# A change to a kernel

A Trainium2 kernel in Tile. Each change is traced through the code before it is run; then its result is given, and at the end why.

## The inputs

From the reference program:

~~~python
D_MODEL = 2048
BATCH = 1
SEQ = 1024
DEPTH = 1
PLE_DIM = 256
D_MIX = D_MODEL
D_GLA = D_MIX // 2
D_SB = D_MIX - D_GLA
GLA_HEADS = 4
GLA_DK = (D_GLA // 2) // GLA_HEADS
GLA_DV = D_GLA // GLA_HEADS
GLA_GATE_RANK = 16
GLA_TAU = 16.0
GLA_CHUNK = 64
SB_HEADS = 8
SB_DH = D_SB // SB_HEADS
SB_BLOCK = 128
EPS = 1e-6
GLA_QK = GLA_HEADS * GLA_DK
SPLITS = [GLA_QK, GLA_QK, D_GLA, D_GLA, GLA_GATE_RANK, D_SB, D_SB, D_SB, D_SB]
D_IN = sum(SPLITS)
kernel_name = "hybrid_gla_stickbreaking_parallel_heads"
_drawn_inputs = setup_inputs
def setup_inputs(seed: int = 0) -> dict:
    key = jax.random.key(seed)
    ks = jax.random.split(key, 12)
    f32 = jnp.float32
    x = jax.random.normal(ks[0], (BATCH, SEQ, D_MODEL), f32)
    p = jax.random.normal(ks[1], (DEPTH, BATCH, SEQ, PLE_DIM), f32)
    g_pre = 1.0 + 0.02 * jax.random.normal(ks[2], (DEPTH, D_MODEL), f32)
    w_in = jax.random.normal(ks[3], (DEPTH, D_MODEL, D_IN), f32) * D_MODEL ** -0.5
    w_a2 = jax.random.normal(ks[4], (DEPTH, GLA_GATE_RANK, GLA_QK), f32) * GLA_GATE_RANK ** -0.5
    b_a = 0.1 * jax.random.normal(ks[5], (DEPTH, GLA_QK), f32)
    g_gla_head = 1.0 + 0.02 * jax.random.normal(ks[6], (DEPTH, GLA_DV), f32)
    w_out = jax.random.normal(ks[7], (DEPTH, D_MIX, D_MODEL), f32) * D_MIX ** -0.5
    g_post = 1.0 + 0.02 * jax.random.normal(ks[8], (DEPTH, D_MODEL), f32)
    w_ple_gate = jax.random.normal(ks[9], (DEPTH, D_MODEL, D_MODEL), f32) * D_MODEL ** -0.5
    b_ple_gate = 0.02 * jax.random.normal(ks[10], (DEPTH, D_MODEL), f32)
    w_ple_proj = jax.random.normal(ks[11], (DEPTH, PLE_DIM, D_MODEL), f32) * PLE_DIM ** -0.5
    return {"x": x, "p": p, "g_pre": g_pre, "w_in": w_in, "w_a2": w_a2, "b_a": b_a,
            "g_gla_head": g_gla_head, "w_out": w_out, "g_post": g_post,
            "w_ple_gate": w_ple_gate, "b_ple_gate": b_ple_gate, "w_ple_proj": w_ple_proj}
def setup_inputs(seed=0):
    import zlib
    import numpy as np
    out = dict(_drawn_inputs(seed))
    spreads = {}
    factors = {}
    for name, (base, spread) in spreads.items():
        noise = np.random.default_rng([zlib.crc32(name.encode()), seed]).standard_normal(out[name].shape)
        drawn = base * np.exp(spread * noise) if base else spread * noise
        out[name] = __import__('jax').numpy.asarray(drawn.astype(out[name].dtype))
    for name, factor in factors.items():
        out[name] = (out[name] * factor).astype(out[name].dtype)
    return out
~~~

## The kernel

This version passes the check below. Parts that the changes do not touch are left out, as marked.

~~~python
from collections import deque
import functools
import heapq
import itertools
import numpy as np
import concourse.bass as bass
from concourse import mybir
from concourse._compat import with_exitstack
F32 = mybir.dt.float32
F32R = mybir.dt.float32r
U8 = mybir.dt.uint8
U16 = mybir.dt.uint16
QT = 256
AF = mybir.ActivationFunctionType
ALU = mybir.AluOpType
P = 128
D = 2048
T = 1024
HT = 512
KT = D // P
HALVES = (0, 1)
GLA_HEADS = 4
SB_HEADS = 8
DK = 128
TAU = 16.0
EPS = 1e-6
PLE = 256
LEVELS = (64, 32, 16, 8, 4, 2, 1)
OFF_GQ, OFF_GK, OFF_GV, OFF_GG, OFF_LR = 0, 512, 1024, 2048, 3072
OFF_SQ, OFF_SK, OFF_SV, OFF_SG = 3088, 4112, 5136, 6160
def unit_offsets():
    offs = []
    for h in range(GLA_HEADS):
        offs += [OFF_GK + P * h, OFF_GQ + P * h, OFF_GV + 2 * P * h, OFF_GV + 2 * P * h + P]
    for h in range(SB_HEADS):
        offs += [OFF_SK + P * h, OFF_SQ + P * h, OFF_SV + P * h]
    return offs
RATE_GLA = 1.0
W0, W1, WG, WO = 5, 5, (5, 5, 3), 2
RATE_SB = 0.9
W3 = 4
V_MID, V_END, VW = ("X", "X"), ("E", "E"), 3
L1, L2, PERIOD = 8, 8, 5
W = 2 * HT
KP = KT // 2
LAG = 10
RATE_BG = 0.5
RATE_TAIL = 1.1
LAST_11 = 4
PACE_QKV, PACE_TAIL = 15, 4
@with_exitstack
def layer(ctx, tc, xT, w_in, w_gate, w_lr, w_a2, b_a, g_pre, g_head, w_out, g_post,
          w_g, b_g, w_p, pT, ident, masks, sel_in, out):
    nc = tc.nc
    V, A, G, PE = nc.vector, nc.scalar, nc.gpsimd, nc.tensor
    dma = nc.sync.dma_start
    dma2 = nc.sync.dma_start
    const = ctx.enter_context(tc.tile_pool(name="const", bufs=1))
    def gap(pool, n):
        pool.tile([P, n // 4], F32, name=f"gap{len(gaps)}")
        gaps.append(n)
    gaps = []
    gap(const, 128)
    act = ctx.enter_context(tc.tile_pool(name="act", bufs=1))
    top = ctx.enter_context(tc.tile_pool(name="top", bufs=1, side="right"))
    gap(top, 224)
    w_open = tc.tile_pool(name="w", bufs=4, side="right")
    wpool = w_open.__enter__()
    dram = ctx.enter_context(tc.tile_pool(name="dram", bufs=1, space=bass.MemoryType.DRAM))
    psum = ctx.enter_context(tc.tile_pool(name="psum", bufs=1, space=bass.MemoryType.PSUM))
    serial = [0]
    def nm(base):
        serial[0] += 1
        return f"{base}_{serial[0]}"
    def ps(tag):
        bufs = {"dn": 4, "z": 2, "t": 1, "o": 1}[tag]
        return psum.tile([P, HT], F32, tag=tag, name=nm(tag), bufs=bufs)
    def load_const(ap, dt=F32):
        t = const.tile(list(ap.shape), dt, name=nm("c"))
        dma(t, ap)
        return t
    def mm(o, lhsT, rhs, start, stop):
        PE.matmul(o, lhsT, rhs, start=start, stop=stop)
    def f(t):
        return t.bitcast(F32)
    A.preload_act_table_set("natural_log_exp_and_others")
    gpre_s = const.tile(list(g_pre.shape), F32, name=nm("c"))
    G.dma_start(gpre_s, g_pre)
    gap(const, 192)
    ones_r = const.tile([P, P], F32R, name="ones_r")
    def split(hi, lo, src, eng=None):
        A.activation(hi, src, AF.Copy)
        (eng or V).tensor_tensor(lo, src, f(hi), op=ALU.subtract)
    def raw_tile():
        return wpool.tile([P, HT], F32, tag="raw", name=nm("raw"), bufs=2)
    new_raw = [raw_tile]
    turn_raw = [0]
    lo_eng = [V]
    def wload(src):
        n = src.shape[-1]
        with tc.high_priority(offset=700):
            raw = new_raw[turn_raw[0] % len(new_raw)]()
            turn_raw[0] += 1
            hi = wpool.tile([P, HT], F32R, tag="hi", name=nm("hi"))
            lo = wpool.tile([P, HT], F32R, tag="lo", name=nm("lo"))
            dma(raw[:, :n], src)
            split(hi[:, :n], lo[:, :n], raw[:, :n], lo_eng[turn_raw[0] % len(lo_eng)])
        return hi, lo
    def act_wide(hf, kp):
        return (act.tile([P, W], F32R, tag=f"h{hf}_{kp}", name=nm("ah")),
                act.tile([P, W], F32R, tag=f"l{hf}_{kp}", name=nm("al")))
    def part(t, k):
        return t[:, (k % 2) * HT:(k % 2 + 1) * HT]
    def front(t):
        return t[:, :QT]
    def back(t):
        return t[:, QT:][:, ::-1]
    def mixed(out, a, b, fn):
        fn(out[:, :QT], front(a), front(b))
        fn(out[:, QT:], back(a), back(b))
    def times(out, a, b):
        V.tensor_tensor(out, a, b, op=ALU.mult)
    def parts(pairs):
        return [tuple(part(t, i) for t in pair) for pair in pairs for i in range(2)]
    def dense(wsrc, acts, halves, evac):
        out_ps = {hf: ps("dn") for hf in halves}
        for q in range(KT // 4):
            hi, lo = wload(wsrc[q])
            for kk in range(4):
                k = 4 * q + kk
                sl = slice(kk * P, (kk + 1) * P)
                for hf in halves:
                    ah, al = acts[hf][k]
                    mm(out_ps[hf], hi[:, sl], ah, k == 0, False)
                    mm(out_ps[hf], lo[:, sl], ah, False, False)
                    mm(out_ps[hf], hi[:, sl], al, False, k == KT - 1)
                if k < KT - 1:
                    step()
        for hf in halves:
            with tc.high_priority(offset=300):
                evac(hf, out_ps[hf])
        step()
    urgent, jobs, beside = deque(), deque(), deque()
    rate = [0.0, 0.0]
    pace = [0, PACE_QKV]
    def advance(queue):
        while queue:
            if next(queue[0], None) is not None:
                return True
            queue.popleft()
        return False
    def step():
        advance(urgent)
        pace[0] += 1
        if pace[0] % pace[1] == 0:
            advance(beside)
        rate[0] += rate[1]
        while rate[0] >= 1.0:
            rate[0] -= 1.0
            advance(jobs)
    def column_sums(z, src, hi, lo):
        split(hi, lo, src)
        mm(z, ones_r, hi, True, False)
        mm(z, ones_r, lo, False, True)
    def rsqrt_mean(acc, n, dst, new):
        z = ps("z")
        column_sums(z, acc, new(F32R), new(F32R))
        a, y, t = new(), new(), new()
        V.tensor_scalar(a, z, 1.0 / n, EPS, op0=ALU.mult, op1=ALU.add)
        A.activation(y, a, AF.Ln)
        A.activation(y, y, AF.Exp, scale=-0.5)
        V.tensor_tensor(t, y, y, op=ALU.mult)
        V.tensor_tensor(t, t, a, op=ALU.mult)
        V.tensor_scalar(t, t, -0.5, 1.5, op0=ALU.mult, op1=ALU.add)
        dst = y if dst is None else dst
        V.tensor_tensor(dst, y, t, op=ALU.mult)
        return dst
    def new_rstd(hf):
        return const.tile([P, HT], F32, tag=f"rstd{hf}", name=nm("rstd"))
    rstd = {}
    def U(n):
        return [w_in[n, q] for q in range(4)]
    x_act = {hf: [None] * KT for hf in HALVES}
    pair = {}
    acc = {}
    lr_ps = {0: ps("t"), 1: ps("o")}
    first = [{hf: ps("dn") for hf in HALVES} for _ in range(2)]
    with tc.tile_pool(name="start", bufs=1) as sp:
        ones = sp.tile([P, P], F32, name="ones")
# ... lines 190 to 192 left out
        for _ in range(14):
            mm(warm[:, :P], ones, ones, True, True)
        lr_raw = sp.tile([P, KT, 16], F32, name="lr_raw")
        lr_w = sp.tile([P, KT, 32], F32, name="lr_w")
# ... lines 197 to 199 left out
        def square(hf, k, raw):
            if k == 0:
                acc[hf] = new_rstd(hf)
                A.activation(acc[hf], raw, AF.Square)
                return
            sq = sp.tile([P, HT], F32, tag=f"sq{hf}", name=nm("sq"), bufs=2)
            A.activation(sq, raw, AF.Square)
            V.tensor_tensor(acc[hf], sq, acc[hf], op=ALU.add)
        def three(n, hf, k, w):
            ah, al = x_act[hf][k]
            (hi, lo), sl = w[n], slice(k % 4 * P, (k % 4 + 1) * P)
            mm(first[n][hf], hi[:, sl], ah, k == 0, False)
            mm(first[n][hf], lo[:, sl], ah, False, False)
            mm(first[n][hf], hi[:, sl], al, False, k == KT - 1)
        for q in range(4):
            w = [wload(w_in[n, q]) for n in range(2)]
            for kk in range(4):
                k = 4 * q + kk
                for hf in HALVES:
                    raw = sp.tile([P, HT], F32, tag="xraw", name=nm("xraw"), bufs=20)
                    with tc.high_priority(offset=2000 if k == 0 and hf == 0 else 0):
                        dma(raw, part(xT[hf, k // 2], k))
                    raws[hf].append(raw)
                    if k % 2 == 0:
                        pair[hf] = act_wide(hf, k // 2)
                    ah, al = (part(t, k) for t in pair[hf])
                    x_act[hf][k] = (ah, al)
                    A.activation(ah, raw, AF.Copy, scale=gpre_s[:, k:k + 1])
                    V.scalar_tensor_tensor(al, raw, gpre_s[:, k:k + 1], f(ah), op0=ALU.mult,
                                           op1=ALU.subtract)
                    squares_left.append((hf, k, raw))
                    if len(squares_left) > LAG:
                        square(*squares_left.popleft())
                    three(0, hf, k, w)
                    if q < 3:
                        three(1, hf, k, w)
                    if (k, hf) == (1, 1):
                        dma(lr_raw, w_lr)
                        V.tensor_tensor(lr_w[:, :, :16], lr_raw,
                                        gpre_s.rearrange("p (k o) -> p k o", o=1).to_broadcast([P, KT, 16]),
                                        op=ALU.mult)
            for hf in HALVES:
                for g in range(4):
                    PE.matmul(lr_ps[hf][32 * g:32 * g + 32], lr_w[:, 4 * q + g], raws[hf][4 * q + g],
                              start=q == 0, stop=q == 3, tile_position=(0, 32 * g))
        for hf in HALVES:
            for k in range(KT - 4, KT):
                three(1, hf, k, w)
        idn, gpost_s, bg_s, ba_s, ghead_s = (load_const(a) for a in (ident, g_post, b_g, b_a, g_head))
        gap(const, 64)
        while squares_left:
            square(*squares_left.popleft())
    o_d = [[dram.tile([P, W], F32, name=f"o_d{kp}_{hf}") for kp in range(KP)] for hf in HALVES]
    og_d = [[dram.tile([P, W], F32, name=f"og_d{n}_{hf}") for n in range(KP)] for hf in HALVES]
    keep = ctx.enter_context(tc.tile_pool(name="keep", bufs=1, reuse_waits="tile"))
    with tc.tile_pool(name="att", bufs=1, reuse_waits="tile") as ap:
        BUFS = {"u": 12, "E": 2, "X": 2, "s": 2, "q": 1, "v": 1, "b": 1, "st": 2, "o": 1, "eb": 4}
        GLA_BUFS = {"a2": 1, "a2c": 2, "sg": 1, "lr": 1, "kt": 1, "o2": 1, "mask": 1}
        SB_BUFS = {"E2": 2, "s2": 2, "X2": 1}
        own = [tc.tile_pool(name="gla", bufs=1, reuse_waits="tile")]
        own.append(own[0].__enter__())
        def to_sb():
            own[0].__exit__(None, None, None)
            own[0] = tc.tile_pool(name="sb", bufs=1, reuse_waits="tile")
            own[1] = own[0].__enter__()
        def at(tag, shape=(P, HT), dt=F32):
            pool, bufs = (ap, BUFS[tag]) if tag in BUFS else (own[1], {**GLA_BUFS, **SB_BUFS}[tag])
            return pool.tile(list(shape), dt, tag=tag, name=nm(tag), bufs=bufs)
        state_tags = itertools.cycle(("st", "st", "sg"))
        eb_gap = []
        lrT = at("lr", dt=F32R)
        mask_s = at("mask", (P, 8 * QT), U8)
        dma(mask_s, masks)
        sel = at("E")
        dma(sel[:, :P + 4], sel_in)
        sel_r = at("X", (P, P), F32R)
        V.tensor_copy(sel_r, sel[:, :P])
        pick = const.tile([P, 4], F32, name="pick")
        gap(const, 224)
        V.tensor_copy(pick, sel[:, P:P + 4])
        def evac_plain(dst, scale=None, paired=True):
            def scaled(out, a, b):
                V.scalar_tensor_tensor(out, a, scale, b, op0=ALU.mult, op1=ALU.mult)
            def go(hf, p):
                dst[hf] = at("u")
                fn = times if scale is None else scaled
                if paired:
                    mixed(dst[hf], p, rstd[hf], fn)
                else:
                    fn(dst[hf], p, rstd[hf])
            return go
        def evac_turned(dst, parts):
            def go(hf, p):
                vt = at("v")
                if parts == 1:
                    mixed(vt, p, rstd[hf], times)
                    dst[hf] = at("u")
                else:
                    times(vt, p, rstd[hf])
                    dst[hf] = (at("u", dt=F32R), at("u", dt=F32R))
                urgent.append(turn(vt, dst[hf], parts))
            return go
        def turn_by_dma(src, n, mid, tag):
            pl = at(mid, (P, 2 * n), U16)
            A.activation(pl.rearrange("p (two n) -> p two n", two=2),
                         src.bitcast(U16)[:, :2 * n].rearrange("p (n two) -> p two n", two=2), AF.Copy)
            tt = at(tag, (P, 2 * n), U16)
            nc.sync.dma_start(tt.rearrange("p (c t) -> p c t", t=P), pl, transpose=True)
            return tt.rearrange("p (two c t) -> p two c t", two=2, t=P)
        def turn(vt, dst, parts):
            w = turn_by_dma(vt, HT, V_MID[parts - 1], V_END[parts - 1])
            for _ in range(VW):
                yield 1
            full = dst if parts == 1 else at("o")
            V.tensor_copy(full.bitcast(U16).rearrange("p (c t two) -> p two c t", c=4, two=2), w)
            if parts == 2:
                split(*dst, full)
            yield 1
        def view(t, start, *dims):
            return bass.AP(t.tensor, t.offset + start, [t.ap[0]] + [list(d) for d in dims])
        def keys(t, hl):
            return view(t, 0, (QT + hl, 2), (2 * hl, P // hl), (1, hl))
        def queries(t, hl):
            return view(t, hl, (QT - hl, 2), (2 * hl, P // hl), (1, hl))
        def four(t):
            return t.rearrange("p (s c t) -> p s c t", s=2, t=P)
        def ch(t, c):
            return t[:, c * P:(c + 1) * P]
        def gla(h, kp, qp, vp):
            while urgent:
                yield 1
            a2, a2h = at("a2", (P, P)), at("X", (P, P), F32R)
            dma2(a2, w_a2[:, h * P:(h + 1) * P])
            split(a2h, a2, a2)
            V.tensor_scalar(a2, a2, pick[:, 1:2], None, op0=ALU.mult)
            V.scalar_tensor_tensor(a2, f(a2h), pick[:, 0:1], a2, op0=ALU.mult, op1=ALU.add)
            a2c = [at("a2c", (P, P), F32R) for _ in HALVES]
            for hf in HALVES:
                V.tensor_scalar(a2c[hf], a2, pick[:, 2 + hf:3 + hf], None, op0=ALU.mult)
            Ss = [None]
            def decays(hf):
                lg = ps("z")
                mm(lg, a2c[hf], lrT, True, True)
                bias = ba_s[:, h:h + 1]
                b = at("b")
                V.tensor_scalar(b, lg, bias, 0.0, op0=ALU.add, op1=ALU.min)
                e = at("E")
                A.activation(e, lg, AF.Abs, bias=bias)
                A.activation(e, e, AF.Exp, scale=-1.0)
                A.activation(e, e, AF.Ln, bias=1.0)
                V.tensor_tensor(b, b, e, op=ALU.subtract)
                for c in range(4):
                    bc = ch(b, c) if c < 2 else ch(b, c)[:, ::-1]
                    V.tensor_tensor_scan(bc, bc, bc, initial=0.0, op0=ALU.add, op1=ALU.bypass)
                return b
            b = decays(0)
            for hf in HALVES:
                k, q = kp[hf], qp[hf]
                sc = at("s")
                G.memset(sc, 0.0)
                qe = at("q")
                A.activation(qe, b, AF.Exp, scale=1.0 / TAU)
                if not eb_gap:
                    eb_gap.append(gap(ap, 128))
                eb = at("eb", (P, 4))
                V.tensor_copy(eb.rearrange("p (s c) -> p s c", s=2), view(qe, P - 1, (P + 1, 2), (P, 2)))
                ke = at("E")
                V.tensor_tensor(four(ke), view(b, P - 1, (P + 1, 2), (P, 2), (0, P)), four(b), op=ALU.subtract)
                A.activation(ke, ke, AF.Exp, scale=1.0 / TAU)
                V.tensor_tensor(ke, ke, k, op=ALU.mult)
                G.tensor_tensor(qe, qe, q, op=ALU.mult)
                def factors(li, tag):
                    hl = LEVELS[li]
                    ref = view(b, hl - 1, (QT + 1, 2), (2 * hl, P // hl), (0, hl))
                    x = at(tag)
                    xk = view(x, 0, (hl, 2), (2 * hl, P // hl), (1, hl))
                    xq = x[:, QT:].rearrange("p (s n h) -> p s n h", s=2, h=hl)
                    V.tensor_tensor(xk, ref, keys(b, hl), op=ALU.subtract)
                    V.tensor_tensor(xq, queries(b, hl), ref, op=ALU.subtract)
                    A.activation(x, x, AF.Exp, scale=1.0 / TAU)
                    times(xk, xk, keys(k, hl))
                    times(xq, xq, queries(q, hl))
                    return x
                def put(li, z):
                    hl = LEVELS[li]
                    m = mask_s[:, QT * li:QT * (li + 1)]
                    V.copy_predicated(queries(sc, hl), *(t.rearrange("p (s n h) -> p s n h", s=2, h=hl)
                                                         for t in (m, z)))
                def level(li, x, z):
                    to, moving = (t.rearrange("p (s j m) -> p s j m", s=2, j=2) for t in (z, x[:, QT:]))
                    for j in range(2):
                        mm(to[:, :, j], ch(x, j), moving[:, :, j], True, True)
                    put(li, z)
                def sums(src):
                    n = src.shape[-1]
                    hi, lo = at("o2", dt=F32R), at("o", dt=F32R)
                    split(hi[:, :n], lo[:, :n], src)
                    return hi[:, :n], lo[:, :n]
                def add_up(hi, lo):
                    n = hi.shape[-1]
                    z = ps("z")
                    mm(z[:, :n], ones_r, hi, True, False)
                    mm(z[:, :n], ones_r, lo, False, True)
                    return z
                def prep_diag():
                    e = at("E")
                    V.tensor_tensor(e, k, q, op=ALU.mult)
                    return sums(e)
                def put_diag(x):
                    c4 = "p (c t) -> p c t"
                    V.copy_predicated(sc.rearrange(c4, c=4),
                                      mask_s[:, 7 * QT:7 * QT + P].rearrange(c4, c=1).to_broadcast([P, 4, P]),
                                      add_up(*x).rearrange(c4, c=4))
                def prep_one():
                    e = at("E", (P, QT))
                    e4 = e.rearrange("p (s n h) -> p s n h", s=2, h=1)
                    V.tensor_tensor(e4, queries(b, 1), keys(b, 1), op=ALU.subtract)
                    A.activation(e, e, AF.Exp, scale=1.0 / TAU)
                    times(e4, e4, keys(k, 1))
                    times(e4, e4, queries(q, 1))
                    return sums(e)
                def pair(i):
                    return [factors(li, "XEX"[i]) for li in (2 * i, 2 * i + 1)]
                def put_pair(i, xs):
                    z = ps("z")
                    for n in range(2):
                        level(2 * i + n, xs[n], z[:, QT * n:QT * (n + 1)])
                xs = pair(0)
                for _ in range(W0):
                    yield 1
                diag = prep_diag()
                for _ in range(W1):
                    yield 1
                tp = ps("t")
                for c in range(4):
                    PE.transpose(ch(tp, c), ch(ke, c), idn)
                ket = at("kt")
                A.activation(ket, tp, AF.Copy)
                put_pair(0, xs)
                put_diag(diag)
                def states(chunks):
                    ds = ps("t")
                    todo = [c for c in chunks if (hf, c) != (1, 2)]
                    for i, c in enumerate(todo):
                        for dv in range(2):
                            mm(ch(ds, 2 * i + dv), ch(ket, c), ch(vp[dv][hf], c), True, True)
                    for i, c in enumerate(todo):
                        S, d = at(next(state_tags), (P, 256)), ds[:, 256 * i:256 * i + 256]
                        if Ss[-1] is None:
                            A.activation(S, d, AF.Copy)
                        else:
                            V.scalar_tensor_tensor(S, Ss[-1], eb[:, c:c + 1], d, op0=ALU.mult, op1=ALU.add)
                        Ss.append(S)
                xs = pair(1)
                for _ in range(WG[0]):
                    yield 1
                ready, xs = xs, pair(2)
                put_pair(1, ready)
                states((0, 1))
                one = prep_one()
                for _ in range(WG[1]):
                    yield 1
                put_pair(2, xs)
                put(6, add_up(*one)[:, :QT])
                for _ in range(WG[2]):
                    yield 1
                ot = (at("o"), at("o2"))
                for pr in range(2):
                    op = ps("o").rearrange("p (v t) -> p v t", v=2)
                    for c in ((0, 1), (3, 2))[pr]:
                        S = Ss.pop(0)
                        for dv in range(2):
                            reg = ch(op[:, dv], c % 2)
                            mm(reg, ch(vp[dv][hf], c), ch(sc, c), True, S is None)
                            if S is not None:
                                mm(reg, ch(S, dv), ch(qe, c), False, True)
                    if pr == 0:
                        states((3, 2))
                    for dv in range(2):
                        A.activation((back if pr else front)(ot[dv]), op[:, dv], AF.Copy)
                    if pr == 0:
                        for _ in range(WO):
                            yield 1
                if hf == 0:
                    b = decays(1)
                sq = at("E")
                A.activation(sq, ot[0], AF.Square)
                sq2 = at("E")
                A.activation(sq2, ot[1], AF.Square)
                V.tensor_tensor(sq, sq, sq2, op=ALU.add)
                for _ in range(3):
                    yield 1
                tags = iter("XEXEX")
                r = rsqrt_mean(sq, 256, None, lambda dt=F32: at(next(tags), dt=dt))
                for dv in range(2):
                    V.scalar_tensor_tensor(ot[dv], ot[dv], ghead_s[:, dv:dv + 1], r,
                                           op0=ALU.mult, op1=ALU.mult)
                    dma2(part(o_d[hf][h], dv), ot[dv])
        def sb():
            scale = float(P) ** -0.5
            tick = [0]
            later = []
            def pause(n):
                for _ in range(n):
                    tick[0] += 1
                    while later and later[0][0] <= tick[0]:
                        heapq.heappop(later)[2]()
                    yield 1
            def at_tick(t, fn):
                heapq.heappush(later, (tick[0] + t, len(order), fn))
                order.append(0)
            order = []
            items = [(hf, pr, c0) for hf in HALVES for pr in range(2)
                     for c0 in range(HT * hf, -1, -HT)]
            for h in range(SB_HEADS):
                while h not in sb_ready or (h == 0 and urgent):
                    yield from pause(1)
                kp, qp, vp = sb_ready.pop(h)
                if h == 0:
                    to_sb()
                kh, kl, qs, carry, accum = {}, {}, {}, {}, {}
                for hf, tag in ((0, "b"), (1, "q")):
                    kh[hf] = at(tag, dt=F32R)
                    kl[hf] = at("u", dt=F32R)
                    split(kh[hf], kl[hf], kp[hf])
                    yield from pause(1)
                def query(hf, qi):
                    if (hf, qi) not in qs and qi < 4:
                        t = at("st", (P, 256), F32R)
                        split(t[:, :P], t[:, P:], ch(qp[hf], qi))
                        qs[hf, qi] = t
                    return qs.get((hf, qi))
                def scores(hf, qi, c0):
                    S = (4 * hf + qi + 1) * P
                    n = min(S, c0 + HT) - c0
                    z = ps("z")
                    t, kf = query(hf, qi), c0 // HT
                    mm(z[:, :n], t[:, :P], kh[kf][:, :n], True, False)
                    mm(z[:, :n], t[:, :P], kl[kf][:, :n], False, False)
                    mm(z[:, :n], t[:, P:], kh[kf][:, :n], False, True)
                    query(hf, qi + 1)
                    kq = at("X", (P, HT + 64))[:, :HT + 1]
                    tag = "E2" if qi % 2 else "E"
                    sg = at(tag)
                    A.activation(kq[:, :n], z[:, :n], AF.Sigmoid, scale=-scale)
                    A.activation(sg[:, :n], z[:, :n], AF.Sigmoid, scale=scale)
                    if c0 == HT * hf:
                        G.memset(kq[:, n:n + 1], 1.0)
                        for t, fill in ((kq, 1.0), (sg, 0.0)):
                            G.affine_select(out=t[:, n - P:n], in_=t[:, n - P:n],
                                            pattern=[[-1, P]], compare_op=ALU.is_gt,
                                            fill=fill, base=0, channel_multiplier=1)
                    else:
                        V.tensor_copy(kq[:, n:n + 1], carry[qi])
                    rev = kq[:, 0:n][:, ::-1]
                    V.tensor_tensor_scan(rev, rev, rev, initial=kq[:, n:n + 1],
                                         op0=ALU.mult, op1=ALU.bypass)
                    if c0 > 0:
                        carry[qi] = at("eb", (P, 4))[:, 0:1]
                        V.tensor_copy(carry[qi], kq[:, 0:1])
                    V.tensor_tensor(sg[:, :n], sg[:, :n], kq[:, 1:n + 1], op=ALU.mult)
                    return turn_by_dma(sg, n, "X2", tag), n
                def turned(out, g, parts):
                    wt = at("v")
                    to = wt.bitcast(U16).rearrange("p (i j t two) -> p two i j t", i=2, j=2, two=2)
                    n = 0
                    for j, (w, wn) in enumerate(parts):
                        m = min(2, wn // P - 2 * g)
                        if m > 0:
                            V.tensor_copy(to[:, :, :m, j], w[:, :, 2 * g:2 * g + m])
                            n = max(n, 256 * (m - 1) + P * (j + 1))
                    wh, wl = at("s", dt=F32R), at("s2", dt=F32R)
                    split(wh[:, :n], wl[:, :n], wt[:, :n])
                    out.extend((wh, wl, n))
                def values(h, vp, accum, item, g, last, w):
                    hf, pr, c0 = item
                    if hf not in accum:
                        accum[hf] = ps("ot"[hf])
                    op, (wh, wl, n) = accum[hf], w
                    for i in range(2):
                        m = min(256, n - 256 * i)
                        reg = op[:, pr * 256:pr * 256 + m]
                        c = 2 * g + i
                        vh, vl = (ch(x, c) for x in vp[c0 // HT])
                        wi = slice(256 * i, 256 * i + m)
                        begin = c0 == HT * hf and c == 0
                        mm(reg, vh, wh[:, wi], begin, False)
                        mm(reg, vl, wh[:, wi], False, False)
                        mm(reg, vh, wl[:, wi], False, last and i == 1)
                    if last and pr == 1:
                        ot = at("o")
                        o4 = ot.rearrange("p (a j t) -> p a j t", a=2, j=2)
                        a4 = op.rearrange("p (a j t) -> p a j t", a=2, j=2)
                        for j in range(2):
                            A.activation(o4[:, :, j], a4[:, :, 1 - j], AF.Copy)
                        dma2(part(o_d[hf][4 + h // 2], h), ot)
                for item in items:
                    hf, pr, c0 = item
                    rows = [scores(hf, 2 * pr, c0)]
                    yield from pause(1)
                    rows.insert(0, scores(hf, 2 * pr + 1, c0))
                    groups = rows[0][1] // 256
                    for g in range(groups):
                        w = []
                        at_tick(L1 + 2 * g, functools.partial(turned, w, g, rows))
                        at_tick(L1 + L2 + 2 * g, functools.partial(
                            values, h, vp, accum, item, g, c0 == 0 and g == groups - 1, w))
                    yield from pause(PERIOD)
            while later:
                yield from pause(1)
        sb_ready = {}
        def norm_first(hf):
            for _ in range(8 if hf == 0 else 1):
                yield 1
            tags = iter("ssEEv")
            rsqrt_mean(acc[hf], D, acc[hf], lambda dt=F32: at(next(tags), dt=dt))
            rstd[hf] = acc[hf]
            for i in range(2):
                t = heads[0][i][hf]
                times(t[:, :QT], t[:, :QT], front(rstd[hf]))
                times(t[:, QT:], t[:, QT:], back(rstd[hf]))
        def low_rank(hf):
            rows, rest = slice(64 * hf, 64 * hf + 64), slice(64 * hf + 32, 64 * hf + 64)
            t, hi, lo = at("v"), at("s", dt=F32R), at("s", dt=F32R)
            mixed(t, lr_ps[hf], rstd[hf], times)
            split(hi, lo, t)
            for _ in range(W3):
                yield 1
            z = ps("z")
            mm(z, sel_r, hi, True, False)
            mm(z, sel_r, lo, False, True)
            A.activation(lrT[rows], z[rows], AF.Copy)
            V.tensor_tensor(lrT[rest], z[rest], f(lrT[rest]), op=ALU.subtract)
        sx_d = {n: [dram.tile([P, W], F32, name=f"{n}x_d{i}") for i in range(4)] for n in ("S1", "S2", "S3", "S4")}
        def x_sums():
            def x_part(hf, k):
                t = at("u")
                dma2(t, part(xT[hf, k // 2], k))
                return t
            def keep(name, k, t):
                dma2(part(sx_d[name][k // 2], k), t)
# ... lines 641 to 659 left out
        rate[1] = RATE_GLA
        heads = [[{}, {}, {}, {}] for _ in range(GLA_HEADS)] + [[{}, {}, {}] for _ in range(SB_HEADS)]
        flat = [(h, i) for h, g in enumerate(heads) for i in range(len(g))]
        for u, (h, i) in enumerate(flat):
            dst = heads[h][i]
            if i == 1 and h < GLA_HEADS:
                ev = evac_plain(dst, float(DK) ** -0.5)
            elif i >= 2:
                ev = evac_turned(dst, 1 if h < GLA_HEADS else 2)
            else:
                ev = evac_plain(dst, paired=h < GLA_HEADS)
            if u == 5:
                beside.append(x_sums())
            if u < 2:
                for hf in HALVES:
                    with tc.high_priority(offset=1500):
                        dst[hf] = at("u")
                        for side, to in ((front, dst[hf][:, :QT]), (back, dst[hf][:, QT:])):
                            A.activation(to, side(first[u][hf]), AF.Copy, scale=1.0 if u == 0 else float(DK) ** -0.5)
                if u == 1:
                    urgent.extend(job(hf) for job in (norm_first, low_rank) for hf in HALVES)
            else:
                dense(U(u), x_act, HALVES, ev)
            if i == len(heads[h]) - 1:
                if h < GLA_HEADS:
                    jobs.append(gla(h, heads[h][0], heads[h][1], heads[h][2:]))
                else:
                    sb_ready[h - GLA_HEADS] = heads[h]
                    if h == GLA_HEADS:
                        jobs.append(sb())
                    rate[1] = RATE_SB if h > GLA_HEADS else rate[1]
        u1_d = dram.tile([P, W], F32, name="u1_d")
        c11_d = [dram.tile([P, W], F32, name=f"c11_d{i}") for i in range(4)]
        g_sets = {"S1": [], "S2": []}
        def x_set(name, hf):
            def load(k):
                t = at("u")
                dma2(t, part(sx_d[name][k // 2], k))
                return t
            ahead_2 = [load(0), load(1)]
            yield 1
            for k in range(8):
                if k % 2 == 0:
                    wides = act_wide(hf, k // 2)
                pair = tuple(part(x, k) for x in wides)
                split(*pair, ahead_2.pop(0))
                g_sets[name].append(pair)
                if k + 2 < 8:
                    ahead_2.append(load(k + 2))
                yield 1
        def small_product(a, src, evac):
            p = ps("dn")
# ... lines 712 to 725 left out
        def keep_u1(j):
            def go(p):
                if j < 6:
                    if j % 2 == 0:
                        u1_s[j // 2] = keep.tile([P, W], F32, tag="ar", name=nm("ar"), bufs=3)
                    A.activation(part(u1_s[j // 2], j), p, AF.Copy)
                    return
                u1_s[j] = at("u")
                A.activation(u1_s[j], p, AF.Copy)
                dma2(part(u1_d, j), u1_s[j])
            return go
        def keep_11(j, new):
            def go(p):
                t = new()
                V.tensor_tensor(t, p, part(u1_s[j // 2], j) if j < 6 else u1_s[j], op=ALU.add)
                dma2(part(c11_d[j // 2], j), t)
            return go
        while beside:
            advance(beside)
        rate[1], pace[1] = RATE_TAIL, PACE_TAIL
        beside.append(x_set("S2", 1))
        for j in range(8):
            small_product(x_act[0][:8], w_gate[0, 0, j], keep_u1(j))
        while beside:
            advance(beside)
        beside.append(x_set("S1", 0))
        pace[1] = 2
        order_11 = (6, 7, 0, 1, 2, 3, 4, 5)
        for j in order_11[:8 - LAST_11]:
            small_product(x_act[0][8:], w_gate[1, 0, j], keep_11(j, lambda: at("u")))
        while urgent or jobs or beside:
            advance(beside)
            advance(urgent) or advance(jobs)
        own[0].__exit__(None, None, None)
    mp = ctx.enter_context(tc.tile_pool(name="mix", bufs=1, reuse_waits="tile"))
    late = [None]
    def mt(tag, bufs, n=W, dt=F32, name=None):
        pool = keep if tag == "ar" else mp if tag in ("wr", "wh", "wl", "cw") else late[0]
        return pool.tile([P, n], dt, tag=tag, name=nm(name or tag), bufs=bufs)
    cw = {}
    def at_cw(j):
        if j % 2 == 0:
            cw[0] = mt("cw", 1)
        return part(cw[0], j)
# ... lines 770 to 772 left out
    late[0] = ctx.enter_context(tc.tile_pool(name="late", bufs=1, reuse_waits="tile", side="right"))
    if True:
        slots = [[(1, kp) for kp in range(4, 8)], [(1, kp) for kp in range(4)], [(0, kp) for kp in range(4)]]
        def drams(name, n):
            return [dram.tile([P, W], F32, name=f"{name}{i}") for i in range(n)]
        def state(which):
            return [act.tile([P, W], F32, tag=f"{which}0_{kp}", name=nm("st")) for kp in range(4, 8)]
        def to_slot(s, i, raw):
            pair = act_wide(*slots[s][i])
            split(*pair, raw)
            return pair
        spare = itertools.cycle((("ar", 3), ("ar", 3), ("ar", 3), ("cw", 1)))
        def staged(src):
            t = mt(*next(spare))
            dma2(t, src)
            return t
        def job(gen):
            jobs.append(gen)
        def drain():
            while jobs:
                advance(jobs)
        def add(dst, a, b):
            V.tensor_tensor(dst, a, b, op=ALU.add)
        def sub(dst, a, b):
            V.tensor_tensor(dst, a, b, op=ALU.subtract)
        def wload2(src):
            raw = mt("wr", 5)
            dma(raw, src)
            return raw
        def wsplit(raw):
            hi, lo = mt("wh", 3, dt=F32R), mt("wl", 3, dt=F32R)
            split(hi, lo, raw)
            return hi, lo
# ... lines 806 to 808 left out
            p = ps("dn")
# ... lines 810 to 821 left out
        def u(j):
            return part(st_u[j // 2], j)
        def v(j):
            return part(st_v[j // 2], j)
        sets = {}
        def fill(name, slot, make):
            pairs = []
            for i in range(4):
                raw = make(i)
                yield 1
                pairs.append(to_slot(slot, i, raw))
                yield 1
            sets[name], sets[name + " pairs"] = parts(pairs), pairs
        def plain(src):
            return lambda i: staged(src[i])
        def both(a, b, op):
            def make(i):
                x, y = staged(a[i]), staged(b[i])
                op(x, x, y)
                return x
            return make
# ... lines 843 to 862 left out
        def squares(hf, c):
            if hf not in squared:
                squared[hf] = mt("acc", 1)
                A.activation(squared[hf], c, AF.Square)
                return
            sq = mt("sq", 1)
            A.activation(sq, c, AF.Square)
            add(squared[hf], sq, squared[hf])
        r = {}
        def norm(hf):
            with tc.high_priority(offset=600):
# ... lines 874 to 886 left out
                V.tensor_tensor(t, s0, t, op=ALU.mult)
        def stream(hf, kp, c):
            x = staged(xT[hf, kp])
            for n in (2 * kp, 2 * kp + 1):
                V.scalar_tensor_tensor(part(c, n), part(c, n), gpost_s[:, n:n + 1], r[hf],
                                       op0=ALU.mult, op1=ALU.mult)
            add(c, c, x)
            dma2(h_d[hf][kp], c)
            yield 1
        wide = {}
        def gate(n, hf, p, other):
            key = n // 8, hf
            if n % 2 == 0:
                wide[key] = mt("ev", 3)
            z = wide[key]
            with soon():
                add(part(z, n), p, other)
            if n % 2 == 0:
                return
            finish(z, hf, n // 2)
        def finish(z, hf, kp):
            o, g = staged(o_d[hf][kp]), mt("sq", 1)
            z3 = z.rearrange("p (a t) -> p a t", a=2)
            V.tensor_tensor(z3, z3, rstd[hf].rearrange("p (o t) -> p o t", o=1).to_broadcast([P, 2, HT]),
                            op=ALU.mult)
            A.activation(g, z, AF.Silu)
            V.tensor_tensor(z, g, o, op=ALU.mult)
            dma2(og_d[hf][kp], z)
        def gates_11():
            for i in range(4):
                finish(staged(c11_d[i]), 0, i)
                yield 1
        t2_d, t3_d = drams("g2_d", 8), drams("g3_d", 8)
        dma2(st_u[3], u1_d)
        for j in range(8):
# ... lines 922 to 930 left out
            with soon():
                add(u(j), p, part(u1_s[j // 2], j) if j < 6 else u(j))
            p = product(g_sets["S1"], w1)
            with soon():
# ... lines 935 to 948 left out
        for j in range(8):
            with ahead():
                w = wsplit(wload2(t3_d[j]))
            p = product(sets["S3"], w)
            gate(j, 1, p, u(j))
            gate(8 + j, 1, p, v(j))
        drain()
        job(fill("A11", 0, plain(og_d[0])))
        for j in range(8):
            with ahead():
                w = wsplit(wload2(w_gate[1, 1, j]))
            p = product(sets["S4"], w)
            gate(8 + j, 0, p, v(j))
        drain()
        st_u, st_v = state("h"), state("l")
# ... lines 964 to 1017 left out
        def stream_1(half, slot):
            pairs = []
            for i in range(4):
                c = staged(c_d[1][4 + i]) if half else st_u[i]
                yield from stream(1, 4 * half + i, c)
                pairs.append(to_slot(slot, i, c))
                yield 1
            sets[half] = parts(pairs)
# ... lines 1026 to 1050 left out
        def load_p(hf):
            raw = staged(pT[hf])
            hi, lo = mt("sq", 1, dt=F32R, name="ph"), mt("acc", 1, dt=F32R, name="pl")
            split(hi, lo, raw)
            p_act[hf] = parts([(hi, lo)])
        turns = [(j, 1) for j in range(16)] + [(n, 0) for j in range(8) for n in (8 + j, j)]
        w_ready = {}
        def prepare(i):
            if i < len(turns) and turns[i] not in w_ready:
                with ahead():
                    wr, wh, wl = mt("pr", 2, 256), mt("ph", 2, 256, F32R), mt("pl", 2, 256, F32R)
                    dma2(wr, w_p[turns[i][0]])
                    split(wh, wl, wr)
                w_ready[turns[i]] = wh, wl
# ... lines 1065 to 1129 left out
        def make_4(i):
            a = staged(h_d[1][4 + i])
            for t in sets["pairs2"][i]:
                add(a, a, f(t))
            return a
# ... lines 1135 to 1160 left out
        for j in range(8):
            with ahead():
# ... lines 1163 to 1165 left out
                w3, w4 = wsplit(t3), wsplit(t4)
            p = product(sets["S3"], w3, embed(8 + j, 0), at=6 if j == 0 else 4)
            with soon():
                gated(8 + j, 0, p, v(j))
# ... lines 1170 to 1173 left out
def units(w):
    n = w.shape[1] // P
    w = w.reshape(4, 4, P, n, P)
    return np.ascontiguousarray(w.transpose(3, 0, 2, 1, 4)).reshape(n, 4, P, 4 * P)
def quarters(w):
    w = w.reshape(2, 8, P, 2, 8, P)
    return np.ascontiguousarray(w.transpose(0, 3, 4, 2, 1, 5)).reshape(2, 2, 8, P, 8 * P)
def columns(v):
    return np.ascontiguousarray(v.reshape(-1, P).T)
def kernel(x, p, g_pre, w_in, w_a2, b_a, g_gla_head, w_out, g_post, w_ple_gate, b_ple_gate,
# ... lines 1184 to 1187 left out
    def c(a):
        return np.ascontiguousarray(np.asarray(a))
    def tokens(a):
        k = a.shape[1] // P
        return c(a.T.reshape(k // 2, 2, P, 2, HT).transpose(3, 0, 2, 1, 4)).reshape(2, k // 2, P, W)
# ... lines 1193 to 1202 left out
        hi = (j % (2 * hl) >= hl).nonzero()[0]
# ... lines 1204 to 1227 left out
    args = {n: nc.dram_tensor(n, a.shape, mybir.dt.from_np(a.dtype), kind="ExternalInput").ap()
            for n, a in ins.items()}
    out = nc.dram_tensor("out", (2, KP, P, W), F32, kind="ExternalOutput").ap()
# ... lines 1231 to 1237 left out
~~~

## The check

Each version is built for the chip and then run in the instruction-level simulator with its race detector on. The run must end, and the outputs must be finite and agree with the reference within bounds. A version can fail by a data race, a semaphore race, a deadlock, NaN or inf, wrong values, a read of memory that it has not written, or a refusal by the build. The simulator fills memory that was never written with NaN and refuses most reads of bytes that still belong to an earlier tile. Tile gives a tile its slot at its first write; tiles of one tag take their slots in the order in which the code first writes them, while other ready work may be reordered; a deadlock over slots is found when the kernel is built.

## Change 1, to the kernel above

~~~diff
--- before.py
+++ after.py
@@ -36,7 +36,7 @@
         offs += [OFF_SK + P * h, OFF_SQ + P * h, OFF_SV + P * h]
     return offs
 RATE_GLA = 1.0
-W0, W1, WG, WO = 5, 5, (5, 5, 3), 2
+W1, WG, WO, W2 = 10, (6, 6, 3), 2, 4
 RATE_SB = 0.9
 W3 = 4
 V_MID, V_END, VW = ("X", "X"), ("E", "E"), 3
@@ -325,9 +325,10 @@
             return t.rearrange("p (s c t) -> p s c t", s=2, t=P)
         def ch(t, c):
             return t[:, c * P:(c + 1) * P]
-        def gla(h, kp, qp, vp):
-            while urgent:
-                yield 1
+        gate_w = {}
+        def gates(h):
+            if h == GLA_HEADS:
+                return
             a2, a2h = at("a2", (P, P)), at("X", (P, P), F32R)
             dma2(a2, w_a2[:, h * P:(h + 1) * P])
             split(a2h, a2, a2)
@@ -336,6 +337,13 @@
             a2c = [at("a2c", (P, P), F32R) for _ in HALVES]
             for hf in HALVES:
                 V.tensor_scalar(a2c[hf], a2, pick[:, 2 + hf:3 + hf], None, op0=ALU.mult)
+            gate_w[h] = a2c
+        def gla(h, kp, qp, vp):
+            while urgent:
+                yield 1
+            if h == 0:
+                gates(0)
+            a2c = gate_w[h]
             Ss = [None]
             def decays(hf):
                 lg = ps("z")
@@ -425,9 +433,6 @@
                     for n in range(2):
                         level(2 * i + n, xs[n], z[:, QT * n:QT * (n + 1)])
                 xs = pair(0)
-                for _ in range(W0):
-                    yield 1
-                diag = prep_diag()
                 for _ in range(W1):
                     yield 1
                 tp = ps("t")
@@ -436,7 +441,6 @@
                 ket = at("kt")
                 A.activation(ket, tp, AF.Copy)
                 put_pair(0, xs)
-                put_diag(diag)
                 def states(chunks):
                     ds = ps("t")
                     todo = [c for c in chunks if (hf, c) != (1, 2)]
@@ -450,12 +454,13 @@
                         else:
                             V.scalar_tensor_tensor(S, Ss[-1], eb[:, c:c + 1], d, op0=ALU.mult, op1=ALU.add)
                         Ss.append(S)
-                xs = pair(1)
+                diag, xs = prep_diag(), pair(1)
                 for _ in range(WG[0]):
                     yield 1
                 ready, xs = xs, pair(2)
                 put_pair(1, ready)
                 states((0, 1))
+                put_diag(diag)
                 one = prep_one()
                 for _ in range(WG[1]):
                     yield 1
@@ -482,12 +487,14 @@
                             yield 1
                 if hf == 0:
                     b = decays(1)
+                else:
+                    gates(h + 1)
                 sq = at("E")
                 A.activation(sq, ot[0], AF.Square)
                 sq2 = at("E")
                 A.activation(sq2, ot[1], AF.Square)
                 V.tensor_tensor(sq, sq, sq2, op=ALU.add)
-                for _ in range(3):
+                for _ in range(W2):
                     yield 1
                 tags = iter("XEXEX")
                 r = rsqrt_mean(sq, 256, None, lambda dt=F32: at(next(tags), dt=dt))
~~~

### Trace

1. The diff in order.
   - Pacing constants: `W0` goes, `W1` 5 to 10, `WG` (5,5,3) to (6,6,3), new `W2` = 4.
   - `gates(h)` takes over the gate weights (tags `a2`, `X`, `a2c`) and stores them in `gate_w[h]`. `gla` calls it for head 0 and reads `gate_w[h]`.
   - `prep_diag` (tags `E`, `o2`, `o`) moves to just before `pair(1)`.
   - `put_diag` (PSUM tag `z`, writes `sc`) moves behind `states((0, 1))`.
   - `gates(h + 1)` runs in half 1 before `sq`.
   - `range(3)` becomes `range(W2)`.

2. Who writes `gate_w[h]` before the read? Head 0 calls `gates(0)`. Heads 1 to 3 are filled in half 1 of the head before, and the jobs run in queue order. `gates(4)` returns at once. `a2c` has 2 slots: `decays(1)`, the last reader of the old pair, is emitted at the end of half 0, before `gates(h + 1)`. Closed. Operands are the old ones, all in SBUF.

3. Does the moved diagonal change values? `prep_diag` reads `k` and `q`, which nothing overwrites. The level puts pair keys with queries of another half block, so they never touch the diagonal. `put_diag` still comes before `ch(sc, c)` is read. `prep_one` takes `o2`/`o` only after `put_diag`'s matmuls are emitted. Closed.

4. Counting yields. `dense` makes 15 + 1 = 16 steps per unit. Let s0 be the final step of unit 15, after which `gla` of head 3 is queued. The two turns occupy `urgent` through s7 (`VW` = 3: `pl` and `tt` at s0, unpack at s3, second turn at s4, unpack at s7), so `gla` starts its body at s8. Old yields per half: 5+5+5+5+3+2+3 = 28, so the end is at s8+56 = s64. New: 10+6+6+3+2+4 = 31, so the end is at s70. The previous head ends at s6 of the next one, before s8, so no drift accumulates.

5. Does head 3 collide with the first SB value turn at s48? Half 1 starts at s39. At s48 `tt0` takes an `E`; at s49 come `prep_diag`'s `E` and two `E` of `pair(1)`. The last needs `tt0` or the first factor released; `tt0`'s release needs `full` in `o` (s51), which waits for diagonal `lo`, read by `put_diag` (s55). That matmul needs one `z` slot of 2. `put_pair(1)`'s `z` can be first written from its first factor alone, the diagonal takes the other slot, and `lo` is released. No cycle there. The `u` demand of the left-out part of `x_sums` cannot be formed.

6. `sb()` begins in the same `advance` in which `gla` 3 ends: s70 instead of s64. Its ticks therefore move 6 steps against the turns of the SB value units. Do the shared tags `X` (2), `E` (2) and `v` (1) still work out? Local calls in a head: key splits at 1 and 2, then items start at c = 3, 9, 15, 21, 27, 33, with the even `scores` (`kq` in `X`, `sg` and its transposed result in `E`) at call c. `at_tick` is taken with tick = c, so `turned` runs at calls c+8 and, for a second group, c+10. The last `values` is at 33+18 = 51, so a head takes 51 calls.

7. Mapping to steps. Calls come one per step to s96, where `rate[1]` becomes 0.9. New count: N(s) = 27 + floor(0.9(s-96)). SB head 1's value unit ended at s96; head 2's ends at s144. N(143) = 27+42 = 69; N(147) = 27+45 = 72. So calls 70, 71, 72 fall in s144..s147. Minus 51, they are local calls 19, 20, 21 of SB head 1. At s146 the sum is nearly an integer, but rounding could only move call 72 to s147, still inside.

8. Code order around s144.
   - `evac` writes `vt0` then `vt1`, both `at("v")`, one slot.
   - s144, urgent: `turn` 0 makes `pl0` in `X` and `tt0` in `E`.
   - s144, job call 19: `turned` of item 2 (c = 9, two groups), g = 1, with `wt = at("v")`.
   - s146 or s147, call 21: item 4's even `scores`: `kq4` in `X`, `sg4` in `E`.
   - s147, urgent: unpack of `tt0`.
   - s148, urgent: `turn` 1 makes `pl1` in `X`, the only reader of `vt1`.

9. Who holds `E` at s144? Item 2's transposed weights, still needed by `turned` g = 1 (call 19), and item 3's (c = 15), whose `turned` comes at call 23. Item 1's went at call 11. Both slots are taken, so `tt0` waits for item 2's tile or item 3's.

10. Can item 2's be released? Its last reader writes `wt`, which needs the single `v` slot, behind `vt1` in code order. `vt0` is freed by the copy to `pl0`, so `vt1` takes the slot and keeps it until `pl1` reads it. Item 3's reader also writes a `v` tile, later still. Everything now hangs on `pl1`.

11. Can `pl1` get an `X`? The `X` order is `pl0`, `kq4`, `pl1`. `pl0` is held until the transposing DMA into `tt0`. `kq4` is read last in the product into `sg4`, whose `E` comes after `tt0`. So both `X` slots wait for `tt0`, and `pl1` may not be first written before `kq4`. Circle: `tt0` waits for item 2's `E`; that waits for `v`; `v` for `pl1`; `pl1` for `X`; `X` for `tt0`. Other work may be reordered, but every member is blocked on a slot, so reordering does not free one.

12. The same rule against the passing version tests it. Danger means local calls 19 to 21 or 31 to 33 all inside one window (s0 to s3 of a turn). Old N(s) = 33 + floor(0.9(s-96)). The windows give: s96, head 0, 33..35; s144, head 1, 25..27; s192, head 2, 17..20; s240, head 3, 9..12; s288, head 4, 1..4; s336, head 4, 45..47; s384, head 5, 37..39. None contains a full triple, s192 missing by one call. The passing code is consistent with the analysis, and the shift of 6 lands s144 exactly on 19..21.

13. Weighing. The gate move, the values and the diagonal's slots close. The slot circle at SB head 2's value turn follows from printed lines and the stated order of first writes, independent of run timing. A slot deadlock is found while the kernel is built, before any run. The forecast is a deadlock over tags `X`, `E` and `v`; the residual doubt is the exact yield phase.

Verdict before the run: it deadlocks (chance of passing: 12 in 100).

### Result

The version passed the check.

## Why change 1 passed

A near version deadlocked:

~~~text
DeadlockException: Deadlock detected!
Tile E_1011_5285 (needed by I-5286, InstDmaTransposeAnt from kernel.py::307) is waiting for a slot of tag 'E' of pool 'att' (bufs=2); all of that tag's slots are held by E_971_5106, E_990_5205.
Tile v_1013_5294 (needed by I-5295, InstTensorCopy from kernel.py::577) is waiting for a slot of tag 'v' of pool 'att' (bufs=1); all of that tag's slots are held by v_1007_5279.
Tile X_1027_5352 (needed by I-5353, InstActivation from kernel.py::304) is waiting for a slot of tag 'X' of pool 'att' (bufs=2); all of that tag's slots are held by X_1010_5283, X_1023_5335.
[cut]
~~~

From that version to this one:

~~~diff
--- before.py
+++ after.py
@@ -37,5 +37,5 @@
     return offs
 RATE_GLA = 1.0
-W1, WG, WO, W2 = 10, (5, 5, 3), 2, 4
+W1, WG, WO, W2 = 10, (6, 6, 3), 2, 4
 RATE_SB = 0.9
 W3 = 4
@@ -326,5 +326,5 @@
         def ch(t, c):
             return t[:, c * P:(c + 1) * P]
-        gate = {}
+        gate_w = {}
         def gates(h):
             if h == GLA_HEADS:
@@ -338,5 +338,5 @@
             for hf in HALVES:
                 V.tensor_scalar(a2c[hf], a2, pick[:, 2 + hf:3 + hf], None, op0=ALU.mult)
-            gate[h] = a2c
+            gate_w[h] = a2c
         def gla(h, kp, qp, vp):
             while urgent:
@@ -344,5 +344,5 @@
             if h == 0:
                 gates(0)
-            a2c = gate[h]
+            a2c = gate_w[h]
             Ss = [None]
             def decays(hf):
@@ -455,6 +455,5 @@
                             V.scalar_tensor_tensor(S, Ss[-1], eb[:, c:c + 1], d, op0=ALU.mult, op1=ALU.add)
                         Ss.append(S)
-                xs = pair(1)
-                diag = prep_diag()
+                diag, xs = prep_diag(), pair(1)
                 for _ in range(WG[0]):
                     yield 1
~~~

The riskiest place is the slot circle over `X`, `E` and `v` in a stick-breaking value turn. It closes when three things coincide: a second group's `turned` falls on or after the step of the first `turn`, `E` holds two transposed tiles, and the next even `kq` precedes the second `turn`.

The near version's `WG` of (5, 5, 3) gives 29 yields per half. `gla` 3 then ends at s66, and SB head 0's call 31 falls on s96. Call 31 is item 4's second `turned`. Call 33, item 6's `kq`, falls on s99, one step before `pl1`.

The message shows this circle. `E_1011` waits on two `E` tiles, `v_1013` on `v_1007` (`vt1`, by the count of names), and `X_1027` on `X_1010` and `X_1023`. Names counted from the code match s96, including the `at("o")` taken at s99.

`WG` of (6, 6, 3) gives 31 yields, so SB starts at s70 and s96 meets calls 27 to 29. Item 3's `E` is already free. At s144 head 1 is at call 32, its `turned` 31 done at s143. At s192 head 2's call 37 does contend, but head 3's first `kq` comes at s197 after `pl1`. The passing kernel had call 33 at s96, past `turned` 31.

The deciding rule, slots taken at first write in code order within a tag, comes from the stated check.

On a chip. No chip run of this version is shown, and a pass in the simulator leaves that open.

The trace in hindsight. Step 6 went wrong: "The last `values` is at 33+18 = 51, so a head takes 51 calls." That assumed each head drains its queue before the next starts. The printed `while later:` stands at the indentation of `for h in range(SB_HEADS):`, outside that loop. A head issues 2 + 6·6 = 38 calls and its tail overlaps the next head, unless `while h not in sb_ready` holds the next one back.

Step 7 subtracted 51 from 70. Subtracting 38 gives local calls 32 to 34 at s144, outside the danger triple.

Step 12's phases from s144 on are wrong for the same reason, so its agreement with the passing kernel proved little. For the old kernel s144 is local call 38. Its s96 figure and the danger triples stand. The mechanism in steps 8 to 11 is real, since the near version met it at s96 with 31 to 33, but it was placed at a phase this version never reaches. In step 13 the claim that the slot circle at SB head 2's value turn follows from the printed lines, and the forecast built on it, fall with it; its first sentence, on the gate move, the values and the diagonal's slots, stands.

To carry over. When a change alters yield counts in generators that share slot tags, fix each generator's period from the indentation of its drain loop, including stalls on readiness, before mapping its calls onto another queue's steps.
